# A change to a kernel

A Trainium2 kernel in Tile for eight cores. Each change is traced through the code before it is run; then its result is given, and at the end why.

## The inputs

From the reference program:

~~~python
D_MODEL = 2048
BATCH = 1
SEQ = 256
DEPTH = 1
MIX_WIDTH = D_MODEL
ATTN_WIDTH = MIX_WIDTH // 2
CONV_WIDTH = MIX_WIDTH - ATTN_WIDTH
HEAD_DIM = 128
N_HEADS = ATTN_WIDTH // HEAD_DIM
CONV_GROUP = 128
N_CONV_GROUPS = CONV_WIDTH // CONV_GROUP
CONV_K = 3
IN_WIDTH = 3 * ATTN_WIDTH + 3 * CONV_WIDTH
MOBA_BLOCK = 256
MOBA_TOPK = 3
Q_CHUNK = 32
D_FF = 5632
FFN_CONV_K = 3
EPS = 1e-6
NEG_INF = -1e30
kernel_name = "hybrid_moba_shortconv_convffn_block"
_drawn_inputs = setup_float32
def setup_float32(seed: int = 0) -> dict:
    key = jax.random.key(0)
    ks = jax.random.split(key, 20)
    f32 = jnp.float32
    nrm = lambda k, shape, s: jax.random.normal(k, shape, f32) * s
    gain = lambda k, shape: 1.0 + 0.02 * jax.random.normal(k, shape, f32)
    return {
        "x": jax.random.normal(ks[0], (BATCH, SEQ, D_MODEL), f32),
        "c": jax.random.normal(ks[1], (BATCH, D_MODEL), f32),
        "w_ada": nrm(ks[2], (DEPTH, D_MODEL, 6 * D_MODEL), 0.5 * D_MODEL ** -0.5),
        "b_ada": nrm(ks[3], (DEPTH, 6 * D_MODEL), 0.02),
        "norm1_g": gain(ks[4], (DEPTH, D_MODEL)),
        "w_in": nrm(ks[5], (DEPTH, D_MODEL, IN_WIDTH), D_MODEL ** -0.5),
        "q_norm_g": gain(ks[6], (DEPTH, HEAD_DIM)),
        "k_norm_g": gain(ks[7], (DEPTH, HEAD_DIM)),
        "conv_w": nrm(ks[8], (DEPTH, CONV_K, CONV_WIDTH), CONV_K ** -0.5),
        "conv_b": nrm(ks[9], (DEPTH, CONV_WIDTH), 0.02),
        "attn_out_g": gain(ks[10], (DEPTH, ATTN_WIDTH)),
        "conv_out_g": gain(ks[11], (DEPTH, CONV_WIDTH)),
        "w_out": nrm(ks[12], (DEPTH, MIX_WIDTH, D_MODEL), MIX_WIDTH ** -0.5),
        "norm2_g": gain(ks[13], (DEPTH, D_MODEL)),
        "w_ffn_up": nrm(ks[14], (DEPTH, D_MODEL, 2 * D_FF), D_MODEL ** -0.5),
        "ffn_conv_w": nrm(ks[15], (DEPTH, FFN_CONV_K, 2 * D_FF), FFN_CONV_K ** -0.5),
        "ffn_conv_b": nrm(ks[16], (DEPTH, 2 * D_FF), 0.02),
        "w_ffn_down": nrm(ks[17], (DEPTH, D_FF, D_MODEL), D_FF ** -0.5),
    }
def setup_float32(seed=0):
    import zlib
    import numpy as np
    out = dict(_drawn_inputs(seed))
    spreads = {}
    factors = {'norm1_g': 7.366,
     'q_norm_g': 8.0,
     'k_norm_g': 8.0,
     'conv_b': 8.0,
     'attn_out_g': 8.0,
     'conv_out_g': 8.0,
     'norm2_g': 8.0,
     'ffn_conv_b': 8.0}
    for name, (base, spread) in spreads.items():
        noise = np.random.default_rng([zlib.crc32(name.encode()), seed]).standard_normal(out[name].shape)
        drawn = base * np.exp(spread * noise) if base else spread * noise
        out[name] = __import__('jax').numpy.asarray(drawn.astype(out[name].dtype))
    for name, factor in factors.items():
        out[name] = (out[name] * factor).astype(out[name].dtype)
    return out
def setup_inputs():
    return {k: jnp.asarray(v).astype(jnp.bfloat16) for k, v in setup_float32(0).items()}
~~~

## The kernel

This version passes the check below. Parts that the changes do not touch are left out, as marked.

~~~python
from contextlib import ExitStack
import numpy as np
import concourse.bass as bass
from concourse import mybir
from concourse.masks import make_identity
MESH = ("core_a", "core_b", "hbm")
QUAD = ("core_b", "hbm")
BF = mybir.dt.bfloat16
F32 = mybir.dt.float32
F16 = mybir.dt.float16
ALU = mybir.AluOpType
ACTF = mybir.ActivationFunctionType
AX = mybir.AxisListType
ENG = mybir.EngineType
EPS = 1e-6
NEG = -1e30
IN_FLIGHT_US = 2.9
LN_SET = "natural_log_exp_and_others"
SILU_SET = "silu_and_others"
def input_shard_spec():
    return {
        "norm1_g": (None, MESH),
        "norm2_g": (None, MESH),
        "w_in": (None, None, "core_a"),
        "conv_w": (None, None, QUAD),
        "conv_b": (None, QUAD),
        "attn_out_g": (None, QUAD),
        "conv_out_g": (None, QUAD),
        "w_out": (None, None, MESH),
        "w_ffn_down": (None, MESH, None),
    }
def kernel(tc, ins, outs):
    nc = tc.nc
    pid = nc.sync.partition_id()
# ... lines 35 to 37 left out
    with ExitStack() as es:
# ... lines 39 to 41 left out
        adap = es.enter_context(tc.sbuf_pool(name="adap", bufs=2))
        bigp = es.enter_context(tc.sbuf_pool(name="bigp", bufs=1))
        xbp = es.enter_context(tc.sbuf_pool(name="xbp", bufs=4))
        psum = es.enter_context(tc.psum_pool(name="psum", bufs=7))
        psum1 = es.enter_context(tc.psum_pool(name="psum1", bufs=1))
        def ct(shape, dt, name):
            return const.tile(shape, dt, name=name)
        def ps(name, dt=F32):
            return psum.tile([128, 512 if dt == F32 else 1024], dt, name=name, tag="ps")
        mm = nc.tensor.matmul
        def ts(eng, o, i, s1, s2=0.0, op0=ALU.mult, op1=ALU.bypass):
            return eng.tensor_scalar(out=o, in0=i, scalar1=s1, scalar2=s2, op0=op0, op1=op1)
        def tt(eng, o, a, b, op):
            return eng.tensor_tensor(out=o, in0=a, in1=b, op=op)
        def stt(o, a, s, b, op0=ALU.mult, op1=ALU.mult):
            return nc.vector.scalar_tensor_tensor(out=o, in0=a, scalar=s, in1=b, op0=op0, op1=op1)
        modg = ct([128, 8, 4], F32, "modg")
        ag_mix = [ct([128, 8, 256], BF, f"ag_mix{j}") for j in range(2)]
        ag_rows = ct([8, 256], F32, "ag_rows")
        ag_x2 = [ct([128, 8, 258], BF, f"ag_x2_{j}") for j in range(2)]
        ag_rows2 = ct([8, 256], F32, "ag_rows2")
        PIECES = [(0, 0, 128), (0, 128, 128), (1, 0, 128), (1, 128, 64), (1, 192, 64)]
        rrecv = [ct([128, 8, w], BF, f"rrecv{i}") for i, (_, _, w) in enumerate(PIECES)]
        fin = [ct([128, 8, 256], BF, f"fin{t}") for t in range(2)]
        nc.scalar.preload_act_table_set(SILU_SET)
        c_sb = ct([128, 16], BF, "c_sb")
        r1 = ct([8, 256], BF, "r1")
        r2 = ct([8, 256], BF, "r2")
        r3 = ct([8, 768], BF, "r3")
        roles = ct([128, 2], F32, "roles")
# ... lines 72 to 75 left out
        nc.scalar.dma_start(out=c_sb[:], in_=ins["c"][0].rearrange("(p kt) -> p kt", p=128))
        bada = ins["b_ada"].rearrange("o (m r c) -> (o m) r c", m=6, r=8)
        nc.scalar.dma_start(out=r2[0:6, :], in_=bada[:, bass.ds(pid_a, 1), :].rearrange("m o c -> m (o c)"))
        nc.scalar.dma_start(out=r2[6:7, :], in_=ins["norm1_g"][:, :])
        nc.scalar.dma_start(out=r2[7:8, :], in_=ins["norm2_g"][:, :])
        ident = ct([128, 128], BF, "ident")
# ... lines 82 to 96 left out
        def load(o, i, us):
            d = nc.sync.dma_start(out=o, in_=i)
            total, dep = 0.0, None
            for prev, pus in reversed(bulk):
                total += pus
                if total >= IN_FLIGHT_US:
                    dep = prev
                    break
            if dep is not None and len(bulk) >= 6:
                tc.add_manual_dep(
                    d.ins, dep.ins.name,
                    mybir.DependencyInfo(mybir.DependencyClass.Sync, mybir.DependencyReason.DATA),
                    reason="bulk window")
            bulk.append((d, us))
        wad = ins["w_ada"][0].rearrange("(p kt) (m r c) -> p kt m r c", p=128, m=6, r=8)
        wada = {}
        def load_ada(m):
            w = adap.tile([128, 16, 256], BF, name=f"wada{m}", tag="wada")
            for h in range(4):
                load(w[:, h * 4:h * 4 + 4, :],
                     wad[:, h * 4:h * 4 + 4, m, bass.ds(pid, 1), :].rearrange("p k o c -> p k (o c)"), 0.8)
            wada[m] = w
        x_sb = [xbp.tile([128, 2048], BF, name=f"x_sb{t}", tag="xb") for t in range(2)]
# ... lines 120 to 123 left out
        w_in = bigp.tile([128, 16, 3, 256], BF, name="w_in", tag="big")
# ... lines 125 to 132 left out
        w_out = ct([128, 16, 256], BF, "w_out")
# ... lines 134 to 137 left out
        load_ada(2)
        load_ada(4)
        load_ada(3)
        wu = ins["w_ffn_up"][0].rearrange("(r j p) (h s c) -> p j r h s c", p=128, j=2, h=2, s=8)
        w_upA = ct([128, 16, 2, 384], BF, "w_upA")
        w_upB = ct([128, 16, 2, 320], BF, "w_upB")
        for w, c0, cw in ((w_upA, 0, 384), (w_upB, 384, 320)):
            for q in range(4):
                for h in range(2):
                    load(w[:, q * 4:q * 4 + 4, h, :],
                         wu[:, q // 2, (q % 2) * 4:(q % 2) * 4 + 4, h, bass.ds(pid, 1), c0:c0 + cw]
                         .rearrange("p r o c -> p r (o c)"), cw / 320.0)
        ident16 = ct([128, 128], F16, "ident16")
        nc.vector.tensor_copy(out=ident16[:], in_=ident[:])
        onesd = ct([128, 128], BF, "onesd")
        nc.vector.memset(onesd[:], 1.0 / 128)
        ones1 = ct([128, 1], BF, "ones1")
        nc.vector.memset(ones1[:], 1.0)
        ones8b = ct([8, 128], F32, "ones8b")
        nc.vector.memset(ones8b[:], 1.0 / 2048)
        selA = ct([8, 128], F32, "selA")
        selC = ct([8, 128], F32, "selC")
# ... lines 160 to 172 left out
        nc.gpsimd.affine_select(out=selC[:], in_=selC[:], compare_op=ALU.is_ge, fill=0.0,
                                base=-4, pattern=[[0, 128]], channel_multiplier=1)
        def rsqrt(dst, src, tmp, scale=1.0):
            nc.scalar.activation(out=tmp, in_=src, func=ACTF.Ln, bias=eps_t[0:src.shape[0]], scale=scale)
            nc.scalar.activation(out=dst, in_=tmp, func=ACTF.Exp, scale=-0.5)
        small = psum1.tile([128, 512], F32, name="small")
        silu_c = ct([128, 16], F32, "silu_c")
        silu_p = ct([128, 16, 2], BF, "silu_p")
# ... lines 181 to 186 left out
        xs = [xbp.tile([128, 2048], F16, name=f"xs{t}", tag="xb") for t in range(2)]
# ... lines 188 to 192 left out
        tp = ps("tp_par", BF)
        for j in range(2):
            nc.tensor.transpose(tp[:, 8 * j:8 + 8 * j], r2[:, j * 128:(j + 1) * 128], ident[0:8, 0:8])
        nc.vector.tensor_copy(out=par[:, 0:16], in_=tp[:, 0:16])
        p2 = par[:, 0:16].rearrange("p (j m) -> p j m", j=2)
        xT = [psum.tile([128, 4, 256], F16, name=f"xT{g}", tag="ps") for g in range(4)]
        for t in range(2):
            for kt in range(16):
                nc.tensor.transpose(xT[kt // 4][:, kt % 4, t * 128:(t + 1) * 128],
                                    xs[t][:, kt * 128:(kt + 1) * 128], ident16[:])
        mods = ct([128, 12], F32, "mods")
        def gemv(m):
            for j in range(2):
                col = m * 2 + j
                for kt in range(16):
                    mm(small[:, 2 * col:2 * col + 2], lhsT=wada[m][:, kt, j * 128:(j + 1) * 128],
                       rhs=silu_p[:, kt, :], start=(kt == 0), stop=(kt == 15))
            nc.vector.tensor_reduce(out=mods[:, 2 * m:2 * m + 2],
                                    in_=small[:, 4 * m:4 * m + 4].rearrange("p (j h) -> p j h", h=2),
                                    op=ALU.add, axis=AX.X)
        msend = ct([128, 4], F32, "msend")
        mtmp = ct([128, 4], F32, "mtmp")
        gemv(1)
        tt(nc.vector, mtmp[:, 0:2], mods[:, 2:4], p2[:, :, 1], ALU.add)
        stt(msend[:, 0:2], mtmp[:, 0:2], 1.0, p2[:, :, 6], ALU.add, ALU.mult)
        gemv0b = ps("gemv0b")
        for kt in range(16):
            for j, o in ((0, small[:, 0:2]), (1, gemv0b[:, 0:2])):
                mm(o, lhsT=wada[0][:, kt, j * 128:(j + 1) * 128], rhs=silu_p[:, kt, :],
                   start=(kt == 0), stop=(kt == 15))
# ... lines 223 to 225 left out
        groups = [list(range(8))]
# ... lines 227 to 229 left out
        sems = iter(cc.sems)
        def bcast(dst, src, pat="R p f -> S p R f"):
            s = next(sems)
            n = cc.remote_dma_broadcast_einops(dst, src, remote_sem=s, repeat=pat)
            cc.wait_inc(s, n, acquire=[dst])
        bcast(modg[:], msend[:])
        nc.vector.tensor_copy(out=r3[:, 704:768], in_=r3[:, 640:704])
        for j in range(2):
            nc.tensor.transpose(tp[:, 64 + 8 * j:72 + 8 * j], r1[:, j * 128:(j + 1) * 128], ident[0:8, 0:8])
        for i in range(5):
            nc.tensor.transpose(tp[:, 80 + 8 * i:88 + 8 * i], r3[:, i * 128:(i + 1) * 128], ident[0:8, 0:8])
        nc.tensor.transpose(tp[:, 120:128], r3[:, 640:768], ident[0:8, 0:8])
        par2 = ct([128, 64], F32, "par2")
        nc.vector.tensor_copy(out=par2[:], in_=tp[:, 64:128])
        p1 = par2[:, 0:16].rearrange("p (j q) -> p j q", j=2)
        p3 = par2[:, 16:64].rearrange("p (i q) -> p i q", q=8)
        gains = ct([128, 2, 2], F32, "gains")
        for b in range(2):
            ts(nc.vector, gains[:, b, :], p1[:, :, 4 + b], roles[:, b:b + 1])
        dconv = ct([128, 2, 3, 128], BF, "dconv")
        for j in range(2):
            for k in range(3):
                ts(nc.vector, dconv[:, j, k, :], ident[:], p1[:, j, k:k + 1])
        hT = ct([128, 16, 256], F16, "hT")
        for kt in range(16):
            r, j = kt // 2, kt % 2
            src = xT[kt // 4][:, kt % 4, :]
            if kt % 2 == 0 or kt in (5,):
                ts(nc.vector, hT[:, kt, :], src, modg[:, r, j:j + 1], modg[:, r, 2 + j:3 + j], ALU.mult, ALU.add)
            else:
                nc.scalar.activation(out=hT[:, kt, :], in_=src, func=ACTF.Identity,
# ... lines 261 to 263 left out
        def at(shape, dt, name):
            return att.tile(shape, dt, name=name)
        qk = [ps(f"qk{j}") for j in range(2)]
        vps = ps("vps")
        kss = ps("kss")
        def proj(o, m, j, kts):
            for kt in kts:
                mm(o, lhsT=w_in[:, kt, m, j * 128:(j + 1) * 128], rhs=hT[:, kt, :],
                   start=(kt == 0), stop=(kt == 15))
        qsq = [at([128, 256], BF, f"qsq{j}") for j in range(2)]
        ksq = [at([128, 256], BF, f"ksq{j}") for j in range(2)]
        qg = [at([128, 256], F16, f"qg{j}") for j in range(2)]
        kn = [at([128, 256], F16, f"kn{j}") for j in range(2)]
        krs = [at([128, 256], F32, f"krs{j}") for j in range(2)]
# ... lines 278 to 280 left out
        S = [None, None]
        mx = at([128, 4], F32, "mx")
        nmx = at([128, 4], F32, "nmx")
        p_sb = [at([128, 384], BF, f"p_sb{j}") for j in range(2)]
        psumr = at([128, 4], F32, "psumr")
        rinv = at([128, 4], F32, "rinv")
        pn = [at([128, 384], BF, f"pn{j}") for j in range(2)]
        v16 = [at([128, 256], BF, f"v16{j}") for j in range(2)]
        vT = [at([128, 256], BF, f"vT{j}") for j in range(2)]
        pT_sb = [at([128, 384], BF, f"pT_sb{j}") for j in range(2)]
        cv = [at([128, 256], F32, f"cv{j}") for j in range(2)]
        cvs = krs
        msq = [at([128, 2, 256], BF, f"msq{j}") for j in range(2)]
        mix = [at([128, 256], BF, f"mix{j}") for j in range(2)]
        def scores(j):
            S[j] = s = ps(f"S{j}")
            mm(s[:, 0:128], lhsT=qg[j][:, 0:128], rhs=kn[j][:, 0:128], start=True, stop=False)
            mm(s[:, 0:128], lhsT=ident[:], rhs=mask[:], start=False, stop=True)
            mm(s[:, 128:384], lhsT=qg[j][:, 128:256], rhs=kn[j][:, 0:256], start=True, stop=False)
            mm(s[:, 256:384], lhsT=ident[:], rhs=mask[:], start=False, stop=True)
        def kstat(j):
            mm(kss[:, j * 256:(j + 1) * 256], lhsT=onesd[:], rhs=ksq[j][:], start=True, stop=True)
        def knorm(j):
            rsqrt(krs[j][:], kss[:, j * 256:(j + 1) * 256], krs[j][:])
            stt(kn[j][:], qk[j][:, 256:512], p1[:, 0, 7:8], krs[j][:])
        BLK = ((0, 128), (128, 384))
        def softmax(j):
            for b, (lo, hi) in enumerate(BLK):
                nc.vector.reduce_max(out=mx[:, 2 * j + b:2 * j + b + 1], in_=S[j][:, lo:hi], axis=AX.X)
            stt(nmx[:, 2 * j:2 * j + 2], mx[:, 2 * j:2 * j + 2], -1.0, rsqs[:, 2 * j:2 * j + 2])
            for b, (lo, hi) in enumerate(BLK):
                c = slice(2 * j + b, 2 * j + b + 1)
                nc.scalar.activation(out=p_sb[j][:, lo:hi], in_=S[j][:, lo:hi], func=ACTF.Exp, bias=nmx[:, c],
                                     scale=rsqs[:, c], accum_out=psumr[:, c])
        def pnorm(j):
            nc.vector.reciprocal(out=rinv[:, 2 * j:2 * j + 2], in_=psumr[:, 2 * j:2 * j + 2])
            for b, (lo, hi) in enumerate(BLK):
                ts(nc.vector, pn[j][:, lo:hi], p_sb[j][:, lo:hi], rinv[:, 2 * j + b:2 * j + b + 1])
        for kt in range(16):
            for j in range(2):
                mm(qk[j][:, 0:256], lhsT=w_in[:, kt, 0, j * 128:(j + 1) * 128], rhs=hT[:, kt, :],
                   start=(kt == 0), stop=(kt == 15))
        for j in range(2):
            nc.scalar.activation(out=qsq[j][:], in_=qk[j][:, 0:256], func=ACTF.Square)
            ts(nc.vector, qg[j][:], qk[j][:, 0:256], p1[:, 0, 6:7])
        proj(qk[0][:, 256:512], 1, 0, range(16))
# ... lines 327 to 330 left out
        nc.scalar.activation(out=ksq[0][:], in_=qk[0][:, 256:512], func=ACTF.Square)
        rsqrt(rsq[:], small[:, 64:68], rsq[:], 1.0 / 128)
        ts(nc.vector, rsqs[:], rsq[:], sm_scale)
        proj(qk[1][:, 256:512], 1, 1, range(8))
        kstat(0)
        knorm(0)
        proj(qk[1][:, 256:512], 1, 1, range(8, 16))
        nc.scalar.activation(out=ksq[1][:], in_=qk[1][:, 256:512], func=ACTF.Square)
        proj(vps[:, 0:256], 2, 0, range(8))
        kstat(1)
        scores(0)
        proj(vps[:, 0:256], 2, 0, range(8, 16))
        knorm(1)
        softmax(0)
        nc.scalar.copy(out=v16[0][:], in_=vps[:, 0:256])
        proj(vps[:, 256:512], 2, 1, range(8))
        scores(1)
        proj(vps[:, 256:512], 2, 1, range(8, 16))
        pnorm(0)
        tt(nc.vector, z[0][:, 2:258], v16[0][:], qk[0][:, 256:512], ALU.mult)
        vp = ps("vp", BF)
        for b in range(2):
            nc.tensor.transpose(vp[:, b * 128:(b + 1) * 128], v16[0][:, b * 128:(b + 1) * 128], ident[:])
        for i in range(3):
            nc.tensor.transpose(vp[:, 512 + i * 128:640 + i * 128], pn[0][:, i * 128:(i + 1) * 128], ident[:])
        softmax(1)
        nc.scalar.copy(out=vT[0][:], in_=vp[:, 0:256])
        nc.vector.tensor_copy(out=pT_sb[0][:], in_=vp[:, 512:896])
        cvp = ps("cvp")
        def conv3(j):
            for k in range(3):
                mm(cvp[:, j * 256:(j + 1) * 256], lhsT=dconv[:, j, k, :], rhs=z[j][:, k:k + 256],
                   start=(k == 0), stop=(k == 2))
        o_ps = ps("o_ps")
        def attn_out(j):
            o = o_ps[:, j * 256:(j + 1) * 256]
            mm(o, lhsT=vT[j][:, 0:128], rhs=pT_sb[j][:, 0:256], start=True, stop=False)
            mm(o_ps[:, j * 256 + 128:j * 256 + 256], lhsT=vT[j][:, 128:256], rhs=pT_sb[j][:, 256:384],
               start=False, stop=True)
        def conv_out(j):
            stt(cv[j][:], cvp[:, j * 256:(j + 1) * 256], p1[:, j, 3:4], qsb[j][:], ALU.add, ALU.mult)
            ts(nc.gpsimd, cvs[j][:], cv[j][:], gains[:, 1, j:j + 1])
        def mix_out(j):
            stt(mix[j][:], o_ps[:, j * 256:(j + 1) * 256], gains[:, 0, j:j + 1], cvs[j][:], ALU.mult, ALU.add)
            bcast(ag_mix[j][:], mix[j][:])
        def mix_sq(j):
            nc.scalar.activation(out=msq[j][:, 0, :], in_=o_ps[:, j * 256:(j + 1) * 256], func=ACTF.Square,
                                 scale=roles[:, 0:1])
            nc.scalar.activation(out=msq[j][:, 1, :], in_=cv[j][:], func=ACTF.Square, scale=roles[:, 1:2])
        qsb = [at([128, 256], F32, f"qsb{j}") for j in range(2)]
        nc.scalar.copy(out=qsb[0][:], in_=qk[0][:, 0:256])
        nc.scalar.copy(out=v16[1][:], in_=vps[:, 256:512])
        nc.scalar.copy(out=qsb[1][:], in_=qk[1][:, 0:256])
        conv3(0)
        attn_out(0)
        conv_out(0)
        tt(nc.vector, z[1][:, 2:258], v16[1][:], qk[1][:, 256:512], ALU.mult)
        mix_out(0)
        vp1 = ps("vp1", BF)
        for b in range(2):
            nc.tensor.transpose(vp1[:, b * 128:(b + 1) * 128], v16[1][:, b * 128:(b + 1) * 128], ident[:])
        pnorm(1)
        conv3(1)
        for i in range(3):
            nc.tensor.transpose(vp1[:, 512 + i * 128:640 + i * 128], pn[1][:, i * 128:(i + 1) * 128], ident[:])
        nc.scalar.copy(out=vT[1][:], in_=vp1[:, 0:256])
        nc.vector.tensor_copy(out=pT_sb[1][:], in_=vp1[:, 512:896])
        mix_sq(0)
        conv_out(1)
        attn_out(1)
        mix_out(1)
        mix_sq(1)
        rows = ps("rows")
        for n in range(4):
            mm(rows[0:1, 0:256], lhsT=ones1[:], rhs=msq[n // 2][:, n % 2, :], start=(n == 0), stop=(n == 3))
# ... lines 406 to 408 left out
        att_cm.__exit__(None, None, None)
        work = es.enter_context(tc.sbuf_pool(name="work", bufs=2, reuse_waits="tile"))
        mg = ct([128, 8], F32, "mg")
        gemv(2)
# ... lines 413 to 418 left out
        xo = ct([128, 2, 256], F32, "xo")
        nc.scalar.copy(out=xo[:], in_=xo_ps[:, 0:512].rearrange("p (j t) -> p j t", j=2))
        acc = [[ps(f"acc{b}{c}") for c in range(2)] for b in range(2)]
        def outproj(j):
            for b in range(2):
                for c in range(2):
                    for q in range(4):
                        r = b * 4 + q
                        mm(acc[b][c][:, 0:256], lhsT=w_out[:, j * 8 + r, c * 128:(c + 1) * 128],
                           rhs=ag_mix[j][:, r, :], start=(j == 0 and q == 0), stop=(j == 1 and q == 3))
        outproj(0)
        tot = ps("tot")
        gemv(4)
        outproj(1)
        for b, sel in ((0, selA), (1, selC)):
            mm(tot[:, b * 256:(b + 1) * 256], lhsT=sel[:], rhs=ag_rows[:], start=True, stop=True)
        rsm = ct([128, 512], F32, "rsm")
        rsqrt(rsm[:], tot[:], rsm[:])
# ... lines 437 to 440 left out
        xoA = ct([128, 2, 256], F32, "xoA")
        for c in range(2):
            ts(nc.gpsimd, xoA[:, c, :], xo[:, c, :], mg[:, 2 + c:3 + c])
        gemv(3)
        x2s = [ct([128, 258], BF, f"x2s{j}") for j in range(2)]
# ... lines 446 to 448 left out
        for c in range(2):
            ta = work.tile([128, 256], F32, name="ta")
            tb = work.tile([128, 256], F32, name="tb")
# ... lines 452 to 456 left out
            if c == 0:
                tt(nc.vector, mg[:, 4:6], mods[:, 6:8], p2[:, :, 3], ALU.add)
            nc.vector.tensor_copy(out=x2s[c][:, 256:258], in_=mg[:, 4 + c:5 + c].to_broadcast([128, 2]))
# ... lines 460 to 474 left out
        def upA(n):
            for s in n:
                for i in range(6):
                    mm(uA[i][:, 0:257], lhsT=w_upA[:, s, i % 2, (i // 2) * 128:(i // 2 + 1) * 128],
                       rhs=ag_x2[s // 8][:, s % 8, 0:257], start=(s == 0), stop=(s == 15))
# ... lines 480 to 485 left out
        nc.scalar.copy(out=rows2_sb[:], in_=rt2[0:1, 0:256])
# ... lines 487 to 506 left out
        def up_evac(u, dt, name, tag):
            y = work.tile([128, 258], dt, name=name, tag=tag, bufs=1)
            tt(nc.vector, y[:, 2:258], u[:, 0:256], rs2[:], ALU.mult)
            ts(nc.vector, y[:, 0:2], u[:, 256:257].to_broadcast([128, 2]), -1.0)
            return y
        def up_const(u, ws, b):
            cst = work.tile([128, 1], F32, name="cst", bufs=6)
            stt(cst[:], u[:, 256:257], ws, b, ALU.mult, ALU.add)
            return cst
# ... lines 516 to 521 left out
        def upB(i, half):
            if i not in uB:
                uB[i] = ps(f"uB{i}")
            for s in range(half * 8, half * 8 + 8):
                lhs = (w_mix[:, s, :, :].rearrange("p h c -> p (h c)") if i == 4 else
                       w_upB[:, s, i % 2, (i // 2) * 128:(i // 2 + 1) * 128])
                mm(uB[i][:, 0:257], lhsT=lhs, rhs=ag_x2[s // 8][:, s % 8, 0:257], start=(s == 0), stop=(s == 15))
        w_mix = xbp.tile([128, 16, 2, 64], BF, name="w_mix", tag="xb")
# ... lines 530 to 534 left out
        for q in range(3):
            uo = []
            for h in range(2):
                y, cst = yA[2 * q + h], cA[2 * q + h]
                u = work.tile([128, 256], F32, name="uo", tag=f"uo{h}")
# ... lines 540 to 544 left out
            sg = work.tile([128, 256], F32, name="sg")
# ... lines 546 to 548 left out
        def evacB(i):
            yB[i] = up_evac(uB[i], F16, f"yB{i}", f"yB{i}")
            if i < 4:
                h, q = i % 2, 3 + i // 2
                cB[i] = up_const(uB[i], wsum[:, h * 6 + q:h * 6 + q + 1], p3[:, q, 6 + h:7 + h])
            else:
                cB[i] = up_const(uB[i], wsum[:, 5:6], wsum[:, 11:12])
        def convB(i):
            o = ps(f"cB{i}")
            for k in range(3):
                mm(o[:, 0:256], lhsT=dB[:, i, k, :], rhs=yB[i][:, k:k + 256], start=(k == 0), stop=(k == 2))
            return o
        def gateB(i, og, ou):
            sg = work.tile([128, 256], F32, name="sg")
            if i < 4:
                nc.scalar.activation(out=sg[:], in_=og[:, 0:256], func=ACTF.Silu, bias=cB[i][:])
                stt(hid[3 + i // 2][:], ou[:, 0:256], cB[i + 1][:], sg[:], ALU.add, ALU.mult)
            else:
                nc.scalar.activation(out=sg[64:128], in_=og[0:64, 0:256], func=ACTF.Silu, bias=cB[i][0:64])
                stt(hid[5][:], og[64:128, 0:256], cB[i][64:128], sg[64:128], ALU.add, ALU.mult)
        w_dn = bigp.tile([128, 6, 2048], BF, name="w_dn", tag="big")
# ... lines 570 to 580 left out
        c0, c1 = convB(0), convB(1)
# ... lines 582 to 589 left out
        def down(t, p, ks):
            if (t, p) not in dn:
                dn[t, p] = ps(f"dn{t}{p}")
            o = dn[t, p][:].rearrange("q (d c) -> q d c", d=8)
            for k in ks:
                pr = 64 if k == 5 else 128
                w = w_dn[0:pr, k, :].rearrange("q (d c) -> q d c", d=8)[:, :, p * 64:(p + 1) * 64]
                mm(o, lhsT=hid[k][:, t * 128:(t + 1) * 128], rhs=w, start=(k == 0), stop=(k == 5))
        rs_tiles = [xbp.tile([128, 8, 256], BF, name=f"rsend{t}", tag="xb") for t in range(2)]
        rsend = [rs_tiles[t][:].rearrange("q d c -> q (d c)")[:, o * 8:(o + w) * 8].rearrange("q (d c) -> q d c", d=8)
                 for t, o, w in PIECES]
        def evac_down(t, p, piece, eng):
            _, o, w = PIECES[piece]
            dst = rsend[piece][:, :, p * 64 - o:p * 64 - o + 64]
            src = dn[t, p][:].rearrange("q (d c) -> q d c", d=8)
            if eng == 0:
                nc.vector.tensor_copy(out=dst, in_=src)
            else:
                nc.scalar.copy(out=dst, in_=src)
        def a2a(piece):
            s = next(sems)
            n = cc.remote_dma_broadcast_einops(rrecv[piece][:], rsend[piece], remote_sem=s,
                                               rearrange="R p S f -> S p R f")
            cc.wait_inc(s, n, acquire=[rrecv[piece][:]])
# ... lines 614 to 634 left out
        nc.scalar.copy(out=x2tok[:], in_=xt_ps[:].rearrange("p (t c) -> p t c", t=2))
# ... lines 636 to 650 left out
        def reduce_piece(i):
            t, o, w = PIECES[i]
            acc_ = ps(f"red{i}")
            for r in range(8):
                mm(acc_[:, 0:w], lhsT=ident[:], rhs=rrecv[i][:, r, :], start=(r == 0), stop=(r == 7))
            tmp = work.tile([128, 128], F32, name="rtmp")
            tt(nc.vector, tmp[:, 0:w], acc_[:, 0:w], g2b[:, o:o + w], ALU.mult)
            tt(nc.vector, fs[i][:], tmp[:, 0:w], x2tok[:, t, o:o + w], ALU.add)
            bcast(fin[t][:, :, o:o + w], fs[i][:])
        def store(t):
            nc.sync.dma_start(out=out[t * 128:(t + 1) * 128, :].rearrange("p (r c) -> p r c", r=8), in_=fin[t][:])
# ... lines 662 to 674 left out
~~~

## The check

Each version is built for the chip and then run in the instruction-level simulator with its race detector on. The run must end, and the outputs must be finite and agree with the reference within bounds. A version can fail by a data race, a semaphore race, a deadlock, NaN or inf, wrong values, a read of memory that it has not written, or a refusal by the build. The simulator fills memory that was never written with NaN and refuses most reads of bytes that still belong to an earlier tile. Tile gives a tile its slot at its first write; tiles of one tag take their slots in the order in which the code first writes them, while other ready work may be reordered; a deadlock over slots is found when the kernel is built.

## Change 1, to the kernel above

~~~diff
--- before.py
+++ after.py
@@ -63,8 +63,9 @@
         PIECES = [(0, 0, 128), (0, 128, 128), (1, 0, 128), (1, 128, 64), (1, 192, 64)]
         rrecv = [ct([128, 8, w], BF, f"rrecv{i}") for i, (_, _, w) in enumerate(PIECES)]
         fin = [ct([128, 8, 256], BF, f"fin{t}") for t in range(2)]
+        c_sb = ct([128, 16], BF, "c_sb")
+        nc.scalar.dma_start(out=c_sb[:], in_=ins["c"][0].rearrange("(p kt) -> p kt", p=128))
         nc.scalar.preload_act_table_set(SILU_SET)
-        c_sb = ct([128, 16], BF, "c_sb")
         r1 = ct([8, 256], BF, "r1")
         r2 = ct([8, 256], BF, "r2")
         r3 = ct([8, 768], BF, "r3")
@@ -73,7 +74,6 @@
         tab[:4, :, 0] = 1.0
         tab[4:, :, 1] = 1.0
         tab_d = nc.inline_tensor(tab)
-        nc.scalar.dma_start(out=c_sb[:], in_=ins["c"][0].rearrange("(p kt) -> p kt", p=128))
         bada = ins["b_ada"].rearrange("o (m r c) -> (o m) r c", m=6, r=8)
         nc.scalar.dma_start(out=r2[0:6, :], in_=bada[:, bass.ds(pid_a, 1), :].rearrange("m o c -> m (o c)"))
         nc.scalar.dma_start(out=r2[6:7, :], in_=ins["norm1_g"][:, :])
@@ -110,10 +110,14 @@
             bulk.append((d, us))
         wad = ins["w_ada"][0].rearrange("(p kt) (m r c) -> p kt m r c", p=128, m=6, r=8)
         wada = {}
-        def load_ada(m):
-            w = adap.tile([128, 16, 256], BF, name=f"wada{m}", tag="wada")
+        def load_ada(m, pool=None):
+            if pool is None:
+                w = adap.tile([128, 16, 256], BF, name=f"wada{m}", tag="wada")
+                w = [w[:, 0:8, :], w[:, 8:16, :]]
+            else:
+                w = [pool.tile([128, 8, 256], BF, name=f"wada{m}_{i}", tag="xb")[:] for i in range(2)]
             for h in range(4):
-                load(w[:, h * 4:h * 4 + 4, :],
+                load(w[h // 2][:, (h % 2) * 4:(h % 2) * 4 + 4, :],
                      wad[:, h * 4:h * 4 + 4, m, bass.ds(pid, 1), :].rearrange("p k o c -> p k (o c)"), 0.8)
             wada[m] = w
         x_sb = [xbp.tile([128, 2048], BF, name=f"x_sb{t}", tag="xb") for t in range(2)]
@@ -137,7 +141,7 @@
                 load(w_out[:, j * 8 + h * 4:j * 8 + h * 4 + 4, :], wo[:, j, h * 4:h * 4 + 4, :], 0.8)
         load_ada(2)
         load_ada(4)
-        load_ada(3)
+        load_ada(3, xbp)
         wu = ins["w_ffn_up"][0].rearrange("(r j p) (h s c) -> p j r h s c", p=128, j=2, h=2, s=8)
         w_upA = ct([128, 16, 2, 384], BF, "w_upA")
         w_upB = ct([128, 16, 2, 320], BF, "w_upB")
@@ -151,6 +155,8 @@
         nc.vector.tensor_copy(out=ident16[:], in_=ident[:])
         onesd = ct([128, 128], BF, "onesd")
         nc.vector.memset(onesd[:], 1.0 / 128)
+        warm_src = ct([128, 512], BF, "warm_src")
+        nc.vector.memset(warm_src[:], 0.0)
         ones1 = ct([128, 1], BF, "ones1")
         nc.vector.memset(ones1[:], 1.0)
         ones8b = ct([8, 128], F32, "ones8b")
@@ -195,34 +201,58 @@
             nc.tensor.transpose(tp[:, 8 * j:8 + 8 * j], r2[:, j * 128:(j + 1) * 128], ident[0:8, 0:8])
         nc.vector.tensor_copy(out=par[:, 0:16], in_=tp[:, 0:16])
         p2 = par[:, 0:16].rearrange("p (j m) -> p j m", j=2)
-        xT = [psum.tile([128, 4, 256], F16, name=f"xT{g}", tag="ps") for g in range(4)]
-        for t in range(2):
-            for kt in range(16):
-                nc.tensor.transpose(xT[kt // 4][:, kt % 4, t * 128:(t + 1) * 128],
-                                    xs[t][:, kt * 128:(kt + 1) * 128], ident16[:])
         mods = ct([128, 12], F32, "mods")
+        def ada_w(m, kt, j):
+            return wada[m][kt // 8][:, kt % 8, j * 128:(j + 1) * 128]
         def gemv(m):
             for j in range(2):
                 col = m * 2 + j
                 for kt in range(16):
-                    mm(small[:, 2 * col:2 * col + 2], lhsT=wada[m][:, kt, j * 128:(j + 1) * 128],
+                    mm(small[:, 2 * col:2 * col + 2], lhsT=ada_w(m, kt, j),
                        rhs=silu_p[:, kt, :], start=(kt == 0), stop=(kt == 15))
             nc.vector.tensor_reduce(out=mods[:, 2 * m:2 * m + 2],
                                     in_=small[:, 4 * m:4 * m + 4].rearrange("p (j h) -> p j h", h=2),
                                     op=ALU.add, axis=AX.X)
+        XB = [(0, 4), (4, 8), (8, 9), (9, 13), (13, 16)]
+        xTb = [psum.tile([128, b - a, 256], F16, name=f"xT{a}", tag="ps") for a, b in XB]
+        def xT(kt):
+            for n, (a, b) in enumerate(XB):
+                if a <= kt < b:
+                    return xTb[n][:, kt - a, :]
+        def xtrans(t):
+            for kt in range(16):
+                nc.tensor.transpose(xT(kt)[:, t * 128:(t + 1) * 128], xs[t][:, kt * 128:(kt + 1) * 128], ident16[:])
         msend = ct([128, 4], F32, "msend")
         mtmp = ct([128, 4], F32, "mtmp")
+        xtrans(0)
         gemv(1)
         tt(nc.vector, mtmp[:, 0:2], mods[:, 2:4], p2[:, :, 1], ALU.add)
         stt(msend[:, 0:2], mtmp[:, 0:2], 1.0, p2[:, :, 6], ALU.add, ALU.mult)
         gemv0b = ps("gemv0b")
-        for kt in range(16):
-            for j, o in ((0, small[:, 0:2]), (1, gemv0b[:, 0:2])):
-                mm(o, lhsT=wada[0][:, kt, j * 128:(j + 1) * 128], rhs=silu_p[:, kt, :],
-                   start=(kt == 0), stop=(kt == 15))
+        def gemv0(kts):
+            for kt in kts:
+                for j, o in ((0, small[:, 0:2]), (1, gemv0b[:, 0:2])):
+                    mm(o, lhsT=ada_w(0, kt, j), rhs=silu_p[:, kt, :], start=(kt == 0), stop=(kt == 15))
+        gemv0(range(8))
+        xtrans(1)
+        nc.vector.tensor_copy(out=r3[:, 704:768], in_=r3[:, 640:704])
+        for j in range(2):
+            nc.tensor.transpose(tp[:, 64 + 8 * j:72 + 8 * j], r1[:, j * 128:(j + 1) * 128], ident[0:8, 0:8])
+        for i in range(5):
+            nc.tensor.transpose(tp[:, 80 + 8 * i:88 + 8 * i], r3[:, i * 128:(i + 1) * 128], ident[0:8, 0:8])
+        nc.tensor.transpose(tp[:, 120:128], r3[:, 640:768], ident[0:8, 0:8])
+        par2 = ct([128, 64], F32, "par2")
+        nc.vector.tensor_copy(out=par2[:], in_=tp[:, 64:128])
+        p1 = par2[:, 0:16].rearrange("p (j q) -> p j q", j=2)
+        p3 = par2[:, 16:64].rearrange("p (i q) -> p i q", q=8)
+        gemv0(range(8, 16))
         for j, o in ((0, small[:, 0:2]), (1, gemv0b[:, 0:2])):
             nc.vector.tensor_reduce(out=mods[:, j:j + 1], in_=o, op=ALU.add, axis=AX.X)
         tt(nc.vector, msend[:, 2:4], mods[:, 0:2], p2[:, :, 0], ALU.add)
+        def warm(n):
+            w = ps("warm")
+            for _ in range(n):
+                mm(w[:], lhsT=onesd[:], rhs=warm_src[:], start=True, stop=True)
         groups = [list(range(8))]
         shared = [modg, *ag_mix, ag_rows, *ag_x2, ag_rows2, *rrecv, *fin]
         cc = es.enter_context(tc.collective(replica_groups=groups, shared_outs=[t[:] for t in shared],
@@ -233,43 +263,34 @@
             n = cc.remote_dma_broadcast_einops(dst, src, remote_sem=s, repeat=pat)
             cc.wait_inc(s, n, acquire=[dst])
         bcast(modg[:], msend[:])
-        nc.vector.tensor_copy(out=r3[:, 704:768], in_=r3[:, 640:704])
-        for j in range(2):
-            nc.tensor.transpose(tp[:, 64 + 8 * j:72 + 8 * j], r1[:, j * 128:(j + 1) * 128], ident[0:8, 0:8])
-        for i in range(5):
-            nc.tensor.transpose(tp[:, 80 + 8 * i:88 + 8 * i], r3[:, i * 128:(i + 1) * 128], ident[0:8, 0:8])
-        nc.tensor.transpose(tp[:, 120:128], r3[:, 640:768], ident[0:8, 0:8])
-        par2 = ct([128, 64], F32, "par2")
-        nc.vector.tensor_copy(out=par2[:], in_=tp[:, 64:128])
-        p1 = par2[:, 0:16].rearrange("p (j q) -> p j q", j=2)
-        p3 = par2[:, 16:64].rearrange("p (i q) -> p i q", q=8)
+        warm(8)
         gains = ct([128, 2, 2], F32, "gains")
         for b in range(2):
             ts(nc.vector, gains[:, b, :], p1[:, :, 4 + b], roles[:, b:b + 1])
-        dconv = ct([128, 2, 3, 128], BF, "dconv")
-        for j in range(2):
-            for k in range(3):
-                ts(nc.vector, dconv[:, j, k, :], ident[:], p1[:, j, k:k + 1])
+        gq = ct([128, 1], F32, "gq")
+        ts(nc.vector, gq[:], p1[:, 0, 6:7], roles[:, 0:1], roles[:, 1:2], ALU.mult, ALU.add)
         hT = ct([128, 16, 256], F16, "hT")
-        for kt in range(16):
+        HORDER = [0, 9, 1, 10, 2, 3, 11, 4, 12, 5, 6, 13, 7, 14, 8, 15]
+        for kt in HORDER:
             r, j = kt // 2, kt % 2
-            src = xT[kt // 4][:, kt % 4, :]
-            if kt % 2 == 0 or kt in (5,):
-                ts(nc.vector, hT[:, kt, :], src, modg[:, r, j:j + 1], modg[:, r, 2 + j:3 + j], ALU.mult, ALU.add)
+            if kt < 9:
+                ts(nc.vector, hT[:, kt, :], xT(kt), modg[:, r, j:j + 1], modg[:, r, 2 + j:3 + j], ALU.mult, ALU.add)
             else:
-                nc.scalar.activation(out=hT[:, kt, :], in_=src, func=ACTF.Identity,
+                nc.scalar.activation(out=hT[:, kt, :], in_=xT(kt), func=ACTF.Identity,
                                      scale=modg[:, r, j:j + 1], bias=modg[:, r, 2 + j:3 + j])
         att_cm = tc.sbuf_pool(name="att", bufs=1)
         att = att_cm.__enter__()
         def at(shape, dt, name):
             return att.tile(shape, dt, name=name)
-        qk = [ps(f"qk{j}") for j in range(2)]
-        vps = ps("vps")
+        qb = [ps(f"q{j}") for j in range(2)]
+        kb = [ps(f"k{j}") for j in range(2)]
+        vb = [ps(f"v{j}") for j in range(2)]
         kss = ps("kss")
         def proj(o, m, j, kts):
-            for kt in kts:
-                mm(o, lhsT=w_in[:, kt, m, j * 128:(j + 1) * 128], rhs=hT[:, kt, :],
-                   start=(kt == 0), stop=(kt == 15))
+            for n in kts:
+                kt = HORDER[n]
+                mm(o[:, 0:256], lhsT=w_in[:, kt, m, j * 128:(j + 1) * 128], rhs=hT[:, kt, :],
+                   start=(n == 0), stop=(n == 15))
         qsq = [at([128, 256], BF, f"qsq{j}") for j in range(2)]
         ksq = [at([128, 256], BF, f"ksq{j}") for j in range(2)]
         qg = [at([128, 256], F16, f"qg{j}") for j in range(2)]
@@ -292,6 +313,9 @@
         cvs = krs
         msq = [at([128, 2, 256], BF, f"msq{j}") for j in range(2)]
         mix = [at([128, 256], BF, f"mix{j}") for j in range(2)]
+        dconv = at([128, 2, 3, 128], BF, "dconv")
+        BLK = ((0, 128), (128, 384))
+        vp, cvp, ob = {}, {}, {}
         def scores(j):
             S[j] = s = ps(f"S{j}")
             mm(s[:, 0:128], lhsT=qg[j][:, 0:128], rhs=kn[j][:, 0:128], start=True, stop=False)
@@ -300,116 +324,126 @@
             mm(s[:, 256:384], lhsT=ident[:], rhs=mask[:], start=False, stop=True)
         def kstat(j):
             mm(kss[:, j * 256:(j + 1) * 256], lhsT=onesd[:], rhs=ksq[j][:], start=True, stop=True)
-        def knorm(j):
+        def knorm_act(j):
             rsqrt(krs[j][:], kss[:, j * 256:(j + 1) * 256], krs[j][:])
-            stt(kn[j][:], qk[j][:, 256:512], p1[:, 0, 7:8], krs[j][:])
-        BLK = ((0, 128), (128, 384))
-        def softmax(j):
+        def knorm_dve(j):
+            stt(kn[j][:], kb[j][:, 0:256], p1[:, 0, 7:8], krs[j][:])
+        def smax(j):
             for b, (lo, hi) in enumerate(BLK):
                 nc.vector.reduce_max(out=mx[:, 2 * j + b:2 * j + b + 1], in_=S[j][:, lo:hi], axis=AX.X)
             stt(nmx[:, 2 * j:2 * j + 2], mx[:, 2 * j:2 * j + 2], -1.0, rsqs[:, 2 * j:2 * j + 2])
+        def sexp(j):
             for b, (lo, hi) in enumerate(BLK):
                 c = slice(2 * j + b, 2 * j + b + 1)
                 nc.scalar.activation(out=p_sb[j][:, lo:hi], in_=S[j][:, lo:hi], func=ACTF.Exp, bias=nmx[:, c],
                                      scale=rsqs[:, c], accum_out=psumr[:, c])
         def pnorm(j):
-            nc.vector.reciprocal(out=rinv[:, 2 * j:2 * j + 2], in_=psumr[:, 2 * j:2 * j + 2])
             for b, (lo, hi) in enumerate(BLK):
-                ts(nc.vector, pn[j][:, lo:hi], p_sb[j][:, lo:hi], rinv[:, 2 * j + b:2 * j + b + 1])
-        for kt in range(16):
+                c = slice(2 * j + b, 2 * j + b + 1)
+                nc.vector.reciprocal(out=rinv[:, c], in_=psumr[:, c])
+                ts(nc.vector, pn[j][:, lo:hi], p_sb[j][:, lo:hi], rinv[:, c])
+        def zmul(j):
+            tt(nc.vector, z[j][:, 2:258], v16[j][:], kb[j][:, 0:256], ALU.mult)
+        def vtrans(j):
+            vp[j] = ps(f"vp{j}", BF)
+            for b in range(2):
+                nc.tensor.transpose(vp[j][:, b * 128:(b + 1) * 128], v16[j][:, b * 128:(b + 1) * 128], ident[:])
+        def ptrans(j):
+            for i in range(3):
+                nc.tensor.transpose(vp[j][:, 512 + i * 128:640 + i * 128], pn[j][:, i * 128:(i + 1) * 128], ident[:])
+        def conv3(j):
+            cvp[j] = ps(f"cvp{j}")
+            for k in range(3):
+                mm(cvp[j][:, 0:256], lhsT=dconv[:, j, k, :], rhs=z[j][:, k:k + 256], start=(k == 0), stop=(k == 2))
+        def attn_out(j):
+            ob[j] = ps(f"o{j}")
+            mm(ob[j][:, 0:256], lhsT=vT[j][:, 0:128], rhs=pT_sb[j][:, 0:256], start=True, stop=False)
+            mm(ob[j][:, 128:256], lhsT=vT[j][:, 128:256], rhs=pT_sb[j][:, 256:384], start=False, stop=True)
+        def conv_out(j):
+            stt(cv[j][:], cvp[j][:, 0:256], p1[:, j, 3:4], qg[j][:], ALU.add, ALU.mult)
+        def conv_gain(j):
+            nc.scalar.activation(out=cvs[j][:], in_=cv[j][:], func=ACTF.Identity, scale=gains[:, 1, j:j + 1])
+        def mix_out(j):
+            stt(mix[j][:], ob[j][:, 0:256], gains[:, 0, j:j + 1], cvs[j][:], ALU.mult, ALU.add)
+            bcast(ag_mix[j][:], mix[j][:])
+        def sq_conv(j):
+            nc.scalar.activation(out=msq[j][:, 1, :], in_=cv[j][:], func=ACTF.Square, scale=roles[:, 1:2])
+        def sq_attn(j):
+            nc.scalar.activation(out=msq[j][:, 0, :], in_=ob[j][:, 0:256], func=ACTF.Square, scale=roles[:, 0:1])
+        for n in range(16):
             for j in range(2):
-                mm(qk[j][:, 0:256], lhsT=w_in[:, kt, 0, j * 128:(j + 1) * 128], rhs=hT[:, kt, :],
-                   start=(kt == 0), stop=(kt == 15))
-        for j in range(2):
-            nc.scalar.activation(out=qsq[j][:], in_=qk[j][:, 0:256], func=ACTF.Square)
-            ts(nc.vector, qg[j][:], qk[j][:, 0:256], p1[:, 0, 6:7])
-        proj(qk[0][:, 256:512], 1, 0, range(16))
+                proj(qb[j], 0, j, (n,))
+        for j in range(2):
+            nc.scalar.activation(out=qsq[j][:], in_=qb[j][:, 0:256], func=ACTF.Square)
+            ts(nc.vector, qg[j][:], qb[j][:, 0:256], gq[:])
+        for j in range(2):
+            for k in range(3):
+                ts(nc.vector, dconv[:, j, k, :], ident[:], p1[:, j, k:k + 1])
+        proj(kb[0], 1, 0, range(16))
         for j in range(2):
             for b in range(2):
                 mm(small[:, 64 + 2 * j + b:65 + 2 * j + b], lhsT=qsq[j][:, b * 128:(b + 1) * 128], rhs=ones1[:],
                    start=True, stop=True)
-        nc.scalar.activation(out=ksq[0][:], in_=qk[0][:, 256:512], func=ACTF.Square)
+        nc.scalar.activation(out=ksq[0][:], in_=kb[0][:, 0:256], func=ACTF.Square)
         rsqrt(rsq[:], small[:, 64:68], rsq[:], 1.0 / 128)
         ts(nc.vector, rsqs[:], rsq[:], sm_scale)
-        proj(qk[1][:, 256:512], 1, 1, range(8))
+        proj(kb[1], 1, 1, range(6))
         kstat(0)
-        knorm(0)
-        proj(qk[1][:, 256:512], 1, 1, range(8, 16))
-        nc.scalar.activation(out=ksq[1][:], in_=qk[1][:, 256:512], func=ACTF.Square)
-        proj(vps[:, 0:256], 2, 0, range(8))
+        knorm_act(0)
+        knorm_dve(0)
+        proj(kb[1], 1, 1, range(6, 16))
+        nc.scalar.activation(out=ksq[1][:], in_=kb[1][:, 0:256], func=ACTF.Square)
+        proj(vb[0], 2, 0, range(6))
         kstat(1)
         scores(0)
-        proj(vps[:, 0:256], 2, 0, range(8, 16))
-        knorm(1)
-        softmax(0)
-        nc.scalar.copy(out=v16[0][:], in_=vps[:, 0:256])
-        proj(vps[:, 256:512], 2, 1, range(8))
+        knorm_act(1)
+        smax(0)
+        knorm_dve(1)
+        sexp(0)
+        proj(vb[0], 2, 0, range(6, 16))
+        nc.scalar.copy(out=v16[0][:], in_=vb[0][:, 0:256])
+        zmul(0)
+        proj(vb[1], 2, 1, range(6))
         scores(1)
-        proj(vps[:, 256:512], 2, 1, range(8, 16))
+        smax(1)
         pnorm(0)
-        tt(nc.vector, z[0][:, 2:258], v16[0][:], qk[0][:, 256:512], ALU.mult)
-        vp = ps("vp", BF)
-        for b in range(2):
-            nc.tensor.transpose(vp[:, b * 128:(b + 1) * 128], v16[0][:, b * 128:(b + 1) * 128], ident[:])
-        for i in range(3):
-            nc.tensor.transpose(vp[:, 512 + i * 128:640 + i * 128], pn[0][:, i * 128:(i + 1) * 128], ident[:])
-        softmax(1)
-        nc.scalar.copy(out=vT[0][:], in_=vp[:, 0:256])
-        nc.vector.tensor_copy(out=pT_sb[0][:], in_=vp[:, 512:896])
-        cvp = ps("cvp")
-        def conv3(j):
-            for k in range(3):
-                mm(cvp[:, j * 256:(j + 1) * 256], lhsT=dconv[:, j, k, :], rhs=z[j][:, k:k + 256],
-                   start=(k == 0), stop=(k == 2))
-        o_ps = ps("o_ps")
-        def attn_out(j):
-            o = o_ps[:, j * 256:(j + 1) * 256]
-            mm(o, lhsT=vT[j][:, 0:128], rhs=pT_sb[j][:, 0:256], start=True, stop=False)
-            mm(o_ps[:, j * 256 + 128:j * 256 + 256], lhsT=vT[j][:, 128:256], rhs=pT_sb[j][:, 256:384],
-               start=False, stop=True)
-        def conv_out(j):
-            stt(cv[j][:], cvp[:, j * 256:(j + 1) * 256], p1[:, j, 3:4], qsb[j][:], ALU.add, ALU.mult)
-            ts(nc.gpsimd, cvs[j][:], cv[j][:], gains[:, 1, j:j + 1])
-        def mix_out(j):
-            stt(mix[j][:], o_ps[:, j * 256:(j + 1) * 256], gains[:, 0, j:j + 1], cvs[j][:], ALU.mult, ALU.add)
-            bcast(ag_mix[j][:], mix[j][:])
-        def mix_sq(j):
-            nc.scalar.activation(out=msq[j][:, 0, :], in_=o_ps[:, j * 256:(j + 1) * 256], func=ACTF.Square,
-                                 scale=roles[:, 0:1])
-            nc.scalar.activation(out=msq[j][:, 1, :], in_=cv[j][:], func=ACTF.Square, scale=roles[:, 1:2])
-        qsb = [at([128, 256], F32, f"qsb{j}") for j in range(2)]
-        nc.scalar.copy(out=qsb[0][:], in_=qk[0][:, 0:256])
-        nc.scalar.copy(out=v16[1][:], in_=vps[:, 256:512])
-        nc.scalar.copy(out=qsb[1][:], in_=qk[1][:, 0:256])
+        vtrans(0)
+        proj(vb[1], 2, 1, range(6, 16))
+        nc.scalar.copy(out=vT[0][:], in_=vp[0][:, 0:256])
+        nc.scalar.copy(out=v16[1][:], in_=vb[1][:, 0:256])
+        sexp(1)
+        ptrans(0)
+        nc.vector.tensor_copy(out=pT_sb[0][:], in_=vp[0][:, 512:896])
         conv3(0)
+        zmul(1)
         attn_out(0)
         conv_out(0)
-        tt(nc.vector, z[1][:, 2:258], v16[1][:], qk[1][:, 256:512], ALU.mult)
+        conv3(1)
+        conv_gain(0)
+        vtrans(1)
+        pnorm(1)
+        ptrans(1)
+        nc.scalar.copy(out=vT[1][:], in_=vp[1][:, 0:256])
+        conv_out(1)
+        conv_gain(1)
+        nc.vector.tensor_copy(out=pT_sb[1][:], in_=vp[1][:, 512:896])
         mix_out(0)
-        vp1 = ps("vp1", BF)
-        for b in range(2):
-            nc.tensor.transpose(vp1[:, b * 128:(b + 1) * 128], v16[1][:, b * 128:(b + 1) * 128], ident[:])
-        pnorm(1)
-        conv3(1)
-        for i in range(3):
-            nc.tensor.transpose(vp1[:, 512 + i * 128:640 + i * 128], pn[1][:, i * 128:(i + 1) * 128], ident[:])
-        nc.scalar.copy(out=vT[1][:], in_=vp1[:, 0:256])
-        nc.vector.tensor_copy(out=pT_sb[1][:], in_=vp1[:, 512:896])
-        mix_sq(0)
-        conv_out(1)
         attn_out(1)
         mix_out(1)
-        mix_sq(1)
+        sq_conv(0)
+        sq_conv(1)
+        sq_attn(0)
+        sq_attn(1)
+        gemv(2)
         rows = ps("rows")
-        for n in range(4):
-            mm(rows[0:1, 0:256], lhsT=ones1[:], rhs=msq[n // 2][:, n % 2, :], start=(n == 0), stop=(n == 3))
+        for n, (j, b) in enumerate(((0, 1), (1, 1), (0, 0), (1, 0))):
+            mm(rows[0:1, 0:256], lhsT=ones1[:], rhs=msq[j][:, b, :], start=(n == 0), stop=(n == 3))
         rows_sb = ct([1, 256], F32, "rows_sb")
         nc.vector.tensor_copy(out=rows_sb[:], in_=rows[0:1, 0:256])
         bcast(ag_rows[:], rows_sb[:], pat="R p f -> S (R p) f")
         att_cm.__exit__(None, None, None)
         work = es.enter_context(tc.sbuf_pool(name="work", bufs=2, reuse_waits="tile"))
         mg = ct([128, 8], F32, "mg")
-        gemv(2)
         tt(nc.vector, mg[:, 0:2], mods[:, 4:6], p2[:, :, 2], ALU.add)
         xo_ps = ps("xo_ps", BF)
         for j in range(2):
@@ -418,34 +452,39 @@
                                     x_own[:, t, j * 128:(j + 1) * 128], ident[:])
         xo = ct([128, 2, 256], F32, "xo")
         nc.scalar.copy(out=xo[:], in_=xo_ps[:, 0:512].rearrange("p (j t) -> p j t", j=2))
-        acc = [[ps(f"acc{b}{c}") for c in range(2)] for b in range(2)]
-        def outproj(j):
-            for b in range(2):
-                for c in range(2):
-                    for q in range(4):
-                        r = b * 4 + q
-                        mm(acc[b][c][:, 0:256], lhsT=w_out[:, j * 8 + r, c * 128:(c + 1) * 128],
-                           rhs=ag_mix[j][:, r, :], start=(j == 0 and q == 0), stop=(j == 1 and q == 3))
-        outproj(0)
-        tot = ps("tot")
         gemv(4)
-        outproj(1)
-        for b, sel in ((0, selA), (1, selC)):
-            mm(tot[:, b * 256:(b + 1) * 256], lhsT=sel[:], rhs=ag_rows[:], start=True, stop=True)
-        rsm = ct([128, 512], F32, "rsm")
-        rsqrt(rsm[:], tot[:], rsm[:])
         tt(nc.vector, mtmp[:, 2:4], mods[:, 8:10], p2[:, :, 4], ALU.add)
         stt(mg[:, 2:4], mtmp[:, 2:4], 1.0, p2[:, :, 7], ALU.add, ALU.mult)
         gA = ct([128, 2], F32, "gA")
         tt(nc.vector, gA[:], mg[:, 0:2], mg[:, 2:4], ALU.mult)
         xoA = ct([128, 2, 256], F32, "xoA")
         for c in range(2):
-            ts(nc.gpsimd, xoA[:, c, :], xo[:, c, :], mg[:, 2 + c:3 + c])
+            nc.scalar.activation(out=xoA[:, c, :], in_=xo[:, c, :], func=ACTF.Identity, scale=mg[:, 2 + c:3 + c])
+        acc = [[ps(f"acc{b}{c}") for c in range(2)] for b in range(2)]
+        def outproj(j, c):
+            for b in range(2):
+                for q in range(4):
+                    r = b * 4 + q
+                    mm(acc[b][c][:, 0:256], lhsT=w_out[:, j * 8 + r, c * 128:(c + 1) * 128],
+                       rhs=ag_mix[j][:, r, :], start=(j == 0 and q == 0), stop=(j == 1 and q == 3))
+        outproj(0, 0)
+        outproj(0, 1)
         gemv(3)
+        outproj(1, 0)
+        tot = ps("tot")
+        for b, sel in ((0, selA), (1, selC)):
+            mm(tot[:, b * 256:(b + 1) * 256], lhsT=sel[:], rhs=ag_rows[:], start=True, stop=True)
+        rsm = ct([128, 512], F32, "rsm")
+        rsqrt(rsm[:], tot[:], rsm[:])
+        outproj(1, 1)
         x2s = [ct([128, 258], BF, f"x2s{j}") for j in range(2)]
         x2 = ct([128, 2, 256], F32, "x2")
         x2sq = ct([128, 2, 256], BF, "x2sq")
         us = []
+        tt(nc.vector, mg[:, 4:6], mods[:, 6:8], p2[:, :, 3], ALU.add)
+        for c in range(2):
+            nc.vector.tensor_copy(out=x2s[c][:, 256:258], in_=mg[:, 4 + c:5 + c].to_broadcast([128, 2]))
+        warm(10)
         for c in range(2):
             ta = work.tile([128, 256], F32, name="ta")
             tb = work.tile([128, 256], F32, name="tb")
@@ -454,9 +493,6 @@
             tt(nc.vector, ta[:], ta[:], tb[:], ALU.add)
             us.append(ta)
             stt(x2s[c][:, 0:256], ta[:], gA[:, c:c + 1], xoA[:, c, :], ALU.mult, ALU.add)
-            if c == 0:
-                tt(nc.vector, mg[:, 4:6], mods[:, 6:8], p2[:, :, 3], ALU.add)
-            nc.vector.tensor_copy(out=x2s[c][:, 256:258], in_=mg[:, 4 + c:5 + c].to_broadcast([128, 2]))
             bcast(ag_x2[c][:], x2s[c][:])
         for c in range(2):
             stt(x2[:, c, :], us[c][:], mg[:, c:c + 1], xo[:, c, :], ALU.mult, ALU.add)
~~~

### Trace

1. The diff in order:
   - `c_sb` and its DMA move ahead of `preload_act_table_set`.
   - `load_ada(m, pool=None)` now yields two halves. With a pool it takes two `[128, 8, 256]` BF tiles of tag "xb". `load_ada(3, xbp)` replaces `load_ada(3)`.
   - `warm_src` `[128, 512]` BF is new.
   - The x transposes split into five PSUM tiles `xTb`; `xtrans(0)`, `gemv(1)`, `gemv0` in halves, `xtrans(1)` and the `tp` parameter transposes are re-sequenced.
   - `warm(n)` writes one "ps" tile that nobody reads.
   - `gq` is new, `HORDER` permutes kt, and `dconv` moves to pool `att`.
   - `qk`/`vps` become `qb`, `kb`, `vb`; `cvp` and `o_ps` become per-j tiles; `qsb` goes and `conv_out` reads `qg`.
   - The gpsimd scalings of `cvs` and `xoA` become ScalarE activations.
   - `gemv(2)`, `gemv(3)`, `gemv(4)`, `outproj`, `tot` and the `x2s[c][:, 256:258]` writes move.

2. `c_sb`. The tile exists before its DMA, and both stay on the scalar queue. The readers are later and Tile orders them by the write. Closed.

3. Indices of `load_ada`. For h = 0, 1, 2, 3 the destination is `w[0][0:4]`, `w[0][4:8]`, `w[1][0:4]`, `w[1][4:8]`; the source is kt 0:4, 4:8, 8:12, 12:16. `ada_w(m, kt, j)` reads `wada[m][kt // 8][:, kt % 8, ...]`: kt 0 gives half 0 row 0, kt 9 gives half 1 row 1, kt 15 gives half 1 row 7. Bytes and readers match.

4. Slots of "xb". `xbp` has `bufs=4`, and that line is outside the diff. A wada3 half takes 8·256·2 = 4096 bytes per partition, the same as `x_sb` (2048·2) and `xs`, so size does not object. Who takes the slots, in the order of first writes? `x_sb0` and `x_sb1` are created just before `w_in`; the load lines 120 to 123 after them are left out. `wada3_0` and `wada3_1` are written inside `load_ada(3, xbp)`, which stands before the `w_upA` loads. `xs0` and `xs1` are created well after that, near line 187, and written in 188 to 192. Before the change the tag had `x_sb0, x_sb1, xs0, xs1`: exactly four. After it the order is `x_sb0, x_sb1, wada3_0, wada3_1, xs0, xs1`: the first four fill the pool and `xs0` is the fifth. Question: what can free a slot for `xs0`?

5. First candidate: `x_sb0` or `x_sb1`. The lines that fill `xs` are left out. `xs` is the F16 form of x that `xtrans` feeds to the PE, with the shape of `x_sb`, one per t; the other x tile seen, `x_own`, is read only as `x_own[:, t, j * 128:...]`, this core's own columns. The full 2048 columns of x are in `x_sb`, so the write of `xs[t]` must read `x_sb[t]`. A tile's release waits for all its accessors. `x_sb0` therefore stays held until `xs0` has been written, and `xs0` cannot be written until it has a slot. `x_sb1` is read by the write of `xs1`, which follows `xs0` in the tag's order. Neither comes free.

6. Second candidate: the wada3 halves. Their last readers are the matmuls of `gemv(3)`, now between `outproj(0, 1)` and `outproj(1, 0)`. Could those be scheduled early, since they need only `wada[3]` and `silu_p`? They write `small[:, 12:16]`. That tile is also read by `rsqrt(rsq[:], small[:, 64:68], ...)`, whose values come through `qsq`, `qb`, `hT`, `xT` and `xs`. Tile serializes same-bank accesses of two engines within a tensor, so `gemv(3)`, later in the code, waits for that ScalarE read, which waits for `xs`. The loop closes: `xs0` needs a wada3 or `x_sb` slot, the wada3 slot needs `gemv(3)`, and `gemv(3)` needs `xs`. Even without the bank edge, `gemv(3)` follows `outproj(0, 0)` in code on the PE, and `outproj` reads `ag_mix`, a descendant of `xs`.

7. Could the wada3 loads simply come after the `xs` writes? Tiles of one tag are first written in code order, and the load calls precede the `xs` writes. So no schedule puts `xs0` before `wada3_0`. The cycle does not depend on timing.

8. PSUM "ps", 7 slots. `tp`, five `xTb` and `gemv0b` make 7. `warm(8)` is the eighth: `tp` ends with the `par2` copy, which is earlier in code and does not need `warm`. The `xTb` tiles have sizes 4, 4, 1, 4, 3 in units of 512 bytes, so each is at most 2 KiB, one bank. `xT(8)` goes to tile n = 2 and `xT(15)` to n = 4, row 2. By `scores(0)`, `qb` has ended with `qsq` and `qg`; live are kb0, kb1, kss, vb0 and S0. No second cycle shows here.

9. Accumulation bits. The Trainium skill's PSUM page says `first_mm` clears bits over the whole bank on the written quadrants. Between `gemv0(range(8))` and `gemv0(range(8, 16))` only `xtrans(1)` and transposes to `tp` run, in other banks; `gemv0`'s two groups sit in `small` and `gemv0b`. No open group is cleared. `kstat(1)` starts after `kstat(0)` has finished. `HORDER` is a permutation of 0 to 15, with start at n = 0 and stop at n = 15.

10. Values. `gq` = q gain · roles[0] + roles[1]: the q gain for an attention core and 1 for a conv core, so `qg` serves both `scores` and `conv_out`, now in F16. `warm_src` is set by memset before `warm` reads it. `mods[:, 6:8]` is written by `gemv(3)` before `mg[:, 4:6]`. Broadcasts keep their count and order, so the semaphores taken by `next(sems)` match.

11. Weighing. Most of the re-sequencing closes. The slot count of tag "xb" does not: six tiles in code order, four slots, and the fifth tile's own write reads the first. The one inference is that the hidden `xs` lines read `x_sb`, and nothing else printed holds those data. The forecast is a cycle over slots, found when the kernel is built.

Verdict before the run: it deadlocks (chance of passing: 7 in 100).

### Result

The version deadlocked.

~~~text
concourse.bass_interp.DeadlockException: Deadlock detected!
Tile wada2_196 (needed by I-197, InstDMACopy from kernel.py::98) is waiting for a slot of tag 'wada' of pool 'adap' (bufs=2); all of that tag's slots are held by wada0_170, wada1_165.
If the tiles on a line above must be live at the same time, raise bufs= for their tag or give some of them another tag.
Core 0, ins I-198, InstDMACopy from kernel.py::98 deadlocked waiting for instruction I-197, InstDMACopy from kernel.py::98 to start in instruction I-198
Core 0, ins I-199, InstDMACopy from kernel.py::98 deadlocked waiting for instruction I-198, InstDMACopy from kernel.py::98 to start in instruction I-199
Core 0, ins I-204, InstDMACopy from kernel.py::98 deadlocked waiting for instruction I-203, InstDMACopy from kernels/tile_own_30aebc74f46
~~~

## Trying a fix

The message says that wada2 (I-197) waits for a slot of tag 'wada', whose 2 slots are held by wada0 and wada1; its last line is cut. Steps 4 and 7 put the wada3 halves before xs0 in tag "xb", but their ring through gemv(3) is not the one reported. Releasing wada1 needs gemv(1), which now follows xtrans(0). That needs xs0, whose first write must follow those of wada3_0 and wada3_1. Those loads stand behind wada2 and wada4 through the bulk window, which closes the ring. `load_ada(3, xbp)` set it off. The repair tried here writes xs first, so that wada3 takes the slots that x_sb likely frees. Larger bufs for "xb" would leave the order, and larger bufs for 'wada' would leave step 5's shortage.

~~~diff
--- before.py
+++ after.py
@@ -142,5 +142,4 @@
         load_ada(2)
         load_ada(4)
-        load_ada(3, xbp)
         wu = ins["w_ffn_up"][0].rearrange("(r j p) (h s c) -> p j r h s c", p=128, j=2, h=2, s=8)
         w_upA = ct([128, 16, 2, 384], BF, "w_upA")
@@ -197,4 +196,5 @@
             ts(nc.vector, xs[t][:], x_sb[t][:], rs1[:, t:t + 1])
         par = ct([128, 72], F32, "par")
+        load_ada(3, xbp)
         tp = ps("tp_par", BF)
         for j in range(2):
~~~

The tag order becomes x_sb0, x_sb1, xs0, xs1, wada3_0, wada3_1, so xs fills the four slots without wada3, and gemv(1) can free the slot of wada2. The halves then reuse 4096-byte slots, and no space is added. Remaining risks are a later hidden reader of x_sb, the wada3 loads now queued after w_up, and a fault in the reordered attention that the deadlock hid. The PSUM recount stays within seven, so a pass is likely. Chance of passing: 82 in 100.

The patched version passed the check.

The run confirms that the order of first writes was the fault; the patched version was not run on a chip. The patch cures it by moving one call, and gives up the place of the `wada3` loads ahead of the 16 `w_ffn_up` loads. "Releasing wada1 needs gemv(1), which now follows xtrans(0)" gives code order only: no printed line ties them by data, both halves of the x transposes stood before `gemv(1)` already before the change, and what still held `wada1` is not shown. `gemv0` is tied to `xs`, because `gemv0b` is first written after the `xTb` tiles. `wada2` and `wada4` together need both "wada" slots, so the slot of `wada0` alone closes the ring. That `x_sb` frees its slots is a guess at left-out lines.

## Why change 1 failed

The rule that decides is Tile's: first writes of one tag go in code order, so a tile can wait for an earlier one of its tag that has no slot trouble of its own. Before the change `load_ada(3)` took its tile from `adap`, and `xs0` and `xs1` followed `x_sb1` directly in "xb". No `w_ada` load then stood in front of `xs` in that tag, however long the "wada" slots stayed taken.

On a chip. The build stops while the instructions are being ordered, so no program exists and nothing reaches a chip.

The trace in hindsight. Steps 4 and 7 decided it: six "xb" tiles up to `xs1`, four slots, `wada3` ahead of `xs`, and an order fixed by code.

One count is false. Step 4 says that the tag had exactly four tiles before the change, and steps 4 and 11 list six after it, but `w_mix` and the two `rsend` tiles carry tag "xb" too, so the printed code has seven and nine. Those three are first written long after `xs`, so the forecast does not turn on them.

The message reports another wait of the same cause, at tag 'wada'. The trace never followed the order of the loads on `nc.sync`, and step 8 counted "ps" slots without noting that `gemv0b` stands behind the `xTb` tiles. The trace's own loop, `xs0` waiting for `gemv(3)`, stands in the code, but the message does not show it.

Step 5 inferred what fills `xs` from left-out lines; the context of the patch prints the write, `ts(nc.vector, xs[t][:], x_sb[t][:], rs1[:, t:t + 1])`, and it does read `x_sb[t]`. No second fault showed: the patched version passed with the rest of the change in place.

To carry over. When a tile is moved into another pool tag, list that tag's first writes in code order against `bufs`, and check whether a later tile that the PE needs stands behind a load queued after loads whose slots only the PE's work frees.
